# Two layers with attention, expert routing, recurrence and a squared-ReLU MLP

A Trainium2 kernel in raw Bass, and a series of changes to it. Each change is traced through the code, then its result is given.

The kernel keeps the 256 rows of `X` in SBUF and runs two layers on them: attention with a spatial gate and a mixture of 32 experts, then a recurrent mixer and an MLP whose activation is a squared ReLU, with a last normalisation. SP streams the large weights through the slots of `mem`, PE multiplies and transposes into the eight banks of `PS`, ACT applies the functions and some copies, and DVE does the elementwise work. Experts are handled in packs of four: `gather` collects the rows, `gate_up` and `down` run each expert, `combine_pack` multiplies `CT` by `Y` into the two `B_COMB` banks, and `add_pack` adds these to `X`. Explicit semaphores order the engines, mostly as running counts compared with a value computed from the pack, expert or block index. Buffers of later phases reuse the arena of earlier ones.

## The inputs

The reference program's inputs, by name, type and shape:

~~~text
x: float32 [1, 256, 1024]
attn_norm_g: float32 [1, 1024]
w_in: float32 [1, 1024, 2560]
sg_norm_g: float32 [1, 512]
w_spatial: float32 [1, 8, 128, 128]
b_spatial: float32 [1, 8, 128]
sb_out_norm_g: float32 [1, 512]
sg_out_norm_g: float32 [1, 512]
w_out: float32 [1, 1024, 1024]
ffn_norm_g: float32 [1, 1024]
w_router_group: float32 [1, 1024, 4]
b_router_group: float32 [1, 4]
w_router_expert: float32 [1, 4, 1024, 8]
b_router_expert: float32 [1, 4, 8]
w_gate: float32 [1, 4, 8, 1024, 512]
w_up: float32 [1, 4, 8, 1024, 512]
w_down: float32 [1, 4, 8, 512, 1024]
final_norm_g: float32 [1024]
g_mix_2: float32 [1, 1024]
w_in_2: float32 [1, 1024, 7168]
b_in_2: float32 [1, 7168]
conv_a_w_2: float32 [1, 31, 1024]
conv_a_b_2: float32 [1, 1024]
ln_g_2: float32 [1, 1024]
ln_b_2: float32 [1, 1024]
w_a_out_2: float32 [1, 1024, 1024]
conv_b_w_2: float32 [1, 4, 1536]
conv_b_b_2: float32 [1, 1536]
w_rg_a_2: float32 [1, 16, 96, 96]
b_rg_a_2: float32 [1, 1536]
w_rg_x_2: float32 [1, 16, 96, 96]
b_rg_x_2: float32 [1, 1536]
lam_2: float32 [1, 1536]
w_b_out_2: float32 [1, 1536, 1024]
w_o_2: float32 [1, 1024, 1024]
g_mlp_2: float32 [1, 1024]
w_1_2: float32 [1, 1024, 4096]
w_2_2: float32 [1, 4096, 1024]
g_final_2: float32 [1024]
~~~

## The kernel

This version passes the check below. Parts that the changes do not touch are left out, as marked.

~~~python
from contextlib import ExitStack
import numpy as np
import concourse.bass as bass
from concourse import mybir
F32 = mybir.dt.float32
I32 = mybir.dt.int32
ALU = mybir.AluOpType
ACT = mybir.ActivationFunctionType
AX_X = mybir.AxisListType.X
P = 128
T = 256
TT = T // P
D = 1024
KC = D // P
EPS = 1e-6
HEADS, HEAD_DIM = 8, 64
SB = HEADS * HEAD_DIM
GROUPS, EXPERTS_PER_GROUP = 4, 8
EXPERTS = GROUPS * EXPERTS_PER_GROUP
D_EXPERT = 512
SLOTS = 32
STRIPS = P // SLOTS
PACK = 4
PACKS = EXPERTS // PACK
F_STRIP = D_EXPERT // STRIPS
D_STRIP = D // STRIPS
EXTRA_MAX = 2 * T // SLOTS - 1
BLOCK = 512
SLOT_FLOATS = KC * BLOCK
RING = 6
IN1_BLOCKS = 5
OUT1_BLOCKS = 2
PRE = IN1_BLOCKS + OUT1_BLOCKS
D_RNN, RNN_HEAD = 1536, 96
RC = D_RNN // P
RG = 4
TAPS_A, TAPS_B = 31, 4
LRU_C = 8.0
D_FF = 4 * D
FC = D_FF // P
IN2_BLOCKS = 14
IN2_ORDER = [2, 3, 0, 1] + list(range(4, IN2_BLOCKS))
ZC = IN2_BLOCKS * 4
Z_GA, Z_VA, Z_XB, Z_GB, Z_SA, Z_SB = 0, 8, 16, 28, 40, 48
MASKED = -1e30
B_COMB, B_GATE, B_DOWN, B_TURN, B_GATHER = 0, 2, 4, 6, 7
V_BIN, V_CAB, V_LNG, V_LNB, V_CBB, V_BRA, V_BRX, V_LAM = 0, 56, 64, 72, 80, 92, 104, 116
def build(nc, A, out):
    ctx = ExitStack()
    with ctx:
        def sb(name, shape, dt=F32):
            return ctx.enter_context(nc.sbuf_tensor(name, shape, dt))
        def sem(name):
            return ctx.enter_context(nc.semaphore(name))
        ARENA = 17408
        mem = sb("mem", [P, RING * SLOT_FLOATS + ARENA])
        slot = [mem[:, s * SLOT_FLOATS:(s + 1) * SLOT_FLOATS] for s in range(RING)]
        def carver(start, end):
            at = [start]
            def carve(*shape):
                n = int(np.prod(shape))
                view = mem[:, at[0]:at[0] + n]
                at[0] += n
                assert at[0] <= end, (at[0], end)
                if len(shape) == 2:
                    view = view.rearrange("p (a b) -> p a b", a=shape[0])
                if len(shape) == 3:
                    view = view.rearrange("p (a b c) -> p a b c", a=shape[0], b=shape[1])
                return view
            return carve
        a0 = RING * SLOT_FLOATS
        aend = a0 + ARENA
        X = sb("X", [P, TT, D])
        HN = sb("HN", [P, TT, KC, P])
        HT = sb("HT", [P, KC, T])
# ... lines 76 to 89 left out
        VEC = sb("VEC", [P, P])
        CAW = sb("CAW", [P, TAPS_A * KC])
        CBW = sb("CBW", [P, TAPS_B * RC])
# ... lines 93 to 104 left out
        PS = ctx.enter_context(nc.psum_tensor("PS", [P, 8, 512], F32))
# ... lines 106 to 108 left out
        V, U, VG = c(TT, SB), c(TT, SB), c(TT, SB)
# ... lines 110 to 120 left out
        XG = c(KC, P)
        CT = c(T)
        silu, hid, hidT = c(2, P), c(2, P), c(2, P)
        Y = c(D)
        extra_f, extra_cmp = c(4, EXPERTS)[0:1], c(16, EXPERTS)[0:1]
        c = carver(4 * SLOT_FLOATS, aend)
        Z = c(ZC, T)
        CU = c(KC, T)
        VB, RB, AB = c(RC, T), c(RC, T), c(RC, T)
        bd_at = 4 * SLOT_FLOATS + (ZC * T + KC * T + 3 * RC * T)
        IB = HN[:, :, :, :].rearrange("p a b c -> p (a b c)")[:, 0:2 * 3 * T].rearrange("p (a b c) -> p a b c", a=2, b=3)
        BDA, BDX = (slot[s][:, 0:RG * 3 * 192].rearrange("p (g r n) -> p g r n", g=RG, r=3) for s in (0, 3))
        c = carver(4 * SLOT_FLOATS, aend)
        FT = c(FC // 2, T)
        fin = c(TT, D)
        x_loaded, small_loaded = sem("x_loaded"), sem("small_loaded")
        router_loaded, table_loaded = sem("router_loaded"), sem("table_loaded")
        bd_loaded = sem("bd_loaded")
        loaded = [sem(f"loaded{s}") for s in range(RING)]
        extra_loaded = [sem(f"extra_loaded{s}") for s in range(3)]
        b2_loaded = [sem(f"b2_loaded{s}") for s in range(4)]
        consts = sem("consts")
        pool_chain, dve_chain, act_chain = sem("pool_chain"), sem("dve_chain"), sem("act_chain")
# ... lines 144 to 151 left out
        qk_ps, qk_ready = sem("qk_ps"), sem("qk_ready")
        vug_ps, v_ready, gelu_ready = sem("vug_ps"), sem("v_ready"), sem("gelu_ready")
        vg_ready = sem("vg_ready")
        score_ps, att_abs, att_ln, att_sp = sem("score_ps"), sem("att_abs"), sem("att_ln"), sem("att_sp")
# ... lines 156 to 160 left out
        extra_ready = sem("extra_ready")
        sel_ready, gath_ps, xg_ready = sem("sel_ready"), sem("gath_ps"), sem("xg_ready")
        ct_ps, ct_ready = sem("ct_ps"), sem("ct_ready")
        gu_done, silu_ready, hid_ready = sem("gu_done"), sem("silu_ready"), sem("hid_ready")
        hidT_ps, hidT_ready, down_done = sem("hidT_ps"), sem("hidT_ready"), sem("down_done")
        y_act, y_dve, comb_ps = sem("y_act"), sem("y_dve"), sem("comb_ps")
        moe_done, moe_out = sem("moe_done"), sem("moe_out")
        x2_ready = sem("x2_ready")
        sel_made, first_ps, first_ready, slot_ranks = sem("sel_made"), sem("first_ps"), sem("first_ready"), sem("slot_ranks")
        tap_step, short_step = [sem(f"tap_step{i}") for i in range(2)], [sem(f"short_step{i}") for i in range(2)]
        w2_used = sem("w2_used")
        lru_square, lru_root, var_in, var_root = sem("lru_square"), sem("lru_root"), sem("var_in"), sem("var_root")
        z_ps, z_bank_free, z_ready = sem("z_ps"), sem("z_bank_free"), sem("z_ready")
# ... lines 174 to 179 left out
        o_ps, x3_ready = sem("o_ps"), sem("x3_ready")
        f_ps, f_relu, f_bank_free, f_ready = sem("f_ps"), sem("f_relu"), sem("f_bank_free"), sem("f_ready")
        mlp_ps, x4_ready = sem("mlp_ps"), sem("x4_ready")
        fin_ready, stored = sem("fin_ready"), sem("stored")
        x_d = A["x"][0].rearrange("(a p) d -> p a d", p=P)
        out_d = out[0].rearrange("(a p) d -> p a d", p=P)
        def by_pk(w):
            return w.rearrange("(p k) n -> p k n", k=KC)
        def by_kp(w):
            return w.rearrange("(k p) n -> p k n", p=P)
        w_in1, w_out1 = by_pk(A["w_in"][0]), by_pk(A["w_out"][0])
        wg_d = A["w_gate"][0].rearrange("g e (p k) n -> (g e) p (k n)", k=KC)
        wu_d = A["w_up"][0].rearrange("g e (p k) n -> (g e) p (k n)", k=KC)
        wd_d = A["w_down"][0].rearrange("g e (k p) n -> (g e) p k n", p=P)
        w_in2 = by_pk(A["w_in_2"][0])
        wa_d, wb_d, wo_d = by_kp(A["w_a_out_2"][0]), by_kp(A["w_b_out_2"][0]), by_kp(A["w_o_2"][0])
        w1_d, w2_d = by_pk(A["w_1_2"][0]), by_kp(A["w_2_2"][0])
        def chunked(s, n):
            return slot[s][:, 0:SLOT_FLOATS // n * n].rearrange("p (k n) -> p k n", n=n)
        b2 = [(w_in2[:, :, b * BLOCK:(b + 1) * BLOCK], 1 + n % 2) for n, b in enumerate(IN2_ORDER)]
        L_B, L_A, L_O, L_F = 14, 18, 20, 22
        b2 += [(wb_d[:, :, 256 * n:256 * (n + 1)], (3 + n) % 4) for n in range(4)]
        b2 += [(wa_d[:, :, BLOCK * n:BLOCK * (n + 1)], (3 + n) % 4) for n in range(2)]
        b2 += [(wo_d[:, :, BLOCK * n:BLOCK * (n + 1)], (1 + n) % 4) for n in range(2)]
        for half in range(2):
            b2 += [(w1_d[:, :, BLOCK * n:BLOCK * (n + 1)], (3 + n) % 4) for n in range(4 * half, 4 * half + 4)]
            b2 += [(w2_d[:, 4 * n:4 * n + 4, :], (3 + n) % 4) for n in range(4 * half, 4 * half + 4)]
        def b2_arrivals(n):
            return 16 * sum(b2[m][1] == b2[n][1] for m in range(n + 1))
        def b2_used_up(n):
            if n < L_B:
                return z_ps, 4 * (n + 1)
            if n < L_A:
                return y_ps, 2 * (n - L_B + 1)
            if n < L_O:
                return y_ps, KC + 4 * (n - L_A + 1)
            if n < L_F:
                return o_ps, 2 * (n - L_O + 1)
            half, b = (n - L_F) // 8, (n - L_F) % 8
            return (f_ps, 16 * half + 4 * (b + 1)) if b < 4 else (w2_used, 4 * half + b - 3)
        def pre_count(n):
            return 16 * (n // RING + 1)
        block = ctx.enter_context(nc.Block())
        @block.sync
        def _(sp):
            sp.dma_start(X[:, 0, :], x_d[:, 0, :]).then_inc(x_loaded, 16)
            sp.dma_start(X[:, 1, :], x_d[:, 1, :]).then_inc(x_loaded, 16)
            for n in range(PRE):
                if n >= RING:
                    sp.wait_ge(qk_ps, 4)
                w, b = (w_in1, n) if n < IN1_BLOCKS else (w_out1, n - IN1_BLOCKS)
                sp.dma_start(chunked(n % RING, BLOCK), w[:, :, b * BLOCK:(b + 1) * BLOCK]).then_inc(loaded[n % RING], 16)
            def load_expert(e, i):
                for part, w in enumerate((wg_d, wu_d)):
                    s = (PRE + 3 * i + part) % RING
                    sp.dma_start(slot[s], w[bass.ds(e, 1)].rearrange("e p n -> p (e n)")).then_inc(loaded[s], 16)
            def load_down(e, i):
                s = (PRE + 3 * i + 2) % RING
                sp.dma_start(chunked(s, D), wd_d[bass.ds(e, 1)].rearrange("e p k n -> p (e k) n")).then_inc(loaded[s], 16)
            sp.wait_ge(qk_ps, 8)
            sp.wait_ge(vug_ps, 2)
# ... lines 241 to 256 left out
            with sp.Fori(0, EXTRA_MAX) as j:
                with sp.If(j < n_extra):
                    e = sp.value_load(extra_i[0:1, 1, bass.ds(j, 1)], min_val=0, max_val=EXPERTS - 1)
                    sp.wait_ge(down_done, j + (EXPERTS - 1))
                    for part, w in enumerate((wg_d, wu_d)):
                        sp.dma_start(slot[1 + part], w[bass.ds(e, 1)].rearrange("e p n -> p (e n)")).then_inc(extra_loaded[part], 16)
                    sp.dma_start(chunked(3, D), wd_d[bass.ds(e, 1)].rearrange("e p k n -> p (e k) n")).then_inc(extra_loaded[2], 16)
            sp.wait_ge(down_done, n_extra + EXPERTS)
            last = {}
            for n, (src, s) in enumerate(b2):
# ... lines 267 to 272 left out
                dst = slot[s][:, 0:src.shape[1] * width].rearrange("p (k n) -> p k n", n=width)
                sp.dma_start(dst, src).then_inc(b2_loaded[s], 16)
            for tt in range(TT):
                sp.wait_ge(fin_ready, tt + 1)
# ... lines 277 to 279 left out
        def _(pool):
            done = [0]
            def link(ins):
                done[0] += 1
                ins.then_inc(pool_chain, 1)
                pool.wait_ge(pool_chain, done[0])
            def triangle(m, inside, outside, compare, row, col, base=0):
                link(nc.gpsimd.memset(m[:, :], inside))
                nc.gpsimd.affine_select(out=m[:, :], in_=m[:, :], compare_op=compare, fill=outside, base=base,
                                        pattern=[[col, P]], channel_multiplier=row).then_inc(consts, 1)
# ... lines 290 to 301 left out
            nc.gpsimd.tensor_copy(iota_s[:, :], iota_i[:, :]).then_inc(consts, 1)
            pool.wait_ge(moe_done, 1)
            link(nc.gpsimd.memset(BDA[:, :, :, :], 0.0))
            link(nc.gpsimd.memset(BDX[:, :, :, :], 0.0))
# ... lines 306 to 316 left out
        N_BD = 12
        N_CONST = 11
        N_SMALL = 8
        @block.scalar
        def _(act):
            done = [0]
            def link(ins):
                done[0] += 1
                ins.then_inc(act_chain, 1)
                act.wait_ge(act_chain, done[0])
            def vec(v):
                return v.rearrange("(p k) -> p k", k=KC)
            half = P // 2
            act.dma_start(gains[:, G_ATTN, :], vec(A["attn_norm_g"][0])).then_inc(small_loaded, 16)
            act.dma_start(wsp, A["w_spatial"][0].rearrange("h t s -> t h s")).then_inc(small_loaded, 16)
            act.dma_start(bsp[0:HEADS], A["b_spatial"][0]).then_inc(small_loaded, 16)
            act.dma_start(sgn_g, A["sg_norm_g"].partition_broadcast(P).rearrange("p a n -> p (a n)")).then_inc(small_loaded, 16)
            act.dma_start(gains[0:half, G_MIX, :], vec(A["sb_out_norm_g"][0])).then_inc(small_loaded, 16)
            act.dma_start(gains[half:P, G_MIX, :], vec(A["sg_out_norm_g"][0])).then_inc(small_loaded, 16)
            act.dma_start(gains[:, G_MIX2, :], vec(A["g_mix_2"][0])).then_inc(small_loaded, 16)
            act.dma_start(gains[:, G_MLP2, :], vec(A["g_mlp_2"][0])).then_inc(small_loaded, 16)
            act.dma_start(gains[:, G_FFN, :], vec(A["ffn_norm_g"][0])).then_inc(router_loaded, 16)
            act.dma_start(wr_group[:, :, :], by_pk(A["w_router_group"][0])).then_inc(router_loaded, 16)
# ... lines 340 to 344 left out
            def rows128(v):
                return v.rearrange("(c p) -> c p", p=P)
# ... lines 347 to 358 left out
            def add_squares(rows_, col, scratch):
                link(nc.scalar.activation(scratch, rows_, ACT.Square, accum_out=ss[:, col:col + 1]))
            def rms(name, col, n, width):
                nc.scalar.activation(rstd[:, col:col + n], ss[:, col:col + n], ACT.Sqrt, scale=1.0 / width,
                                     bias=eps[:, :]).then_inc(rms_ready[name], 1)
            def row_squares(name, col):
                for tt in range(TT):
                    add_squares(X[:, tt, :], col + tt, square)
                rms(name, col, TT, D)
# ... lines 368 to 379 left out
            for n in range(2, 6):
                act.wait_ge(vug_ps, n + 1)
                dst = (U if n < 4 else VG)[:, n % 2, :]
                nc.scalar.activation(dst, PS[:, 4 + n % 4, :], ACT.Gelu_apprx_tanh).then_inc(gelu_ready, 1)
            act.wait_ge(gelu_ready, 4)
            for tt in range(TT):
                add_squares(VG[:, tt, :], 2 + tt, square[:, 0:SB])
            rms("vg", 2, TT, SB)
            def att_log(h):
                act.wait_ge(score_ps, h + 1)
                if h >= 2:
                    act.wait_ge(att_sp, h - 1)
                e = att_e[:, h % 2, :]
                link(nc.scalar.activation(e, PS[:, h % 2, 0:3 * P], ACT.Abs))
                link(nc.scalar.activation(e, e, ACT.Exp, scale=-1.0))
                nc.scalar.activation(e, e, ACT.Ln, bias=1.0).then_inc(att_ln, 1)
            def att_weights(h):
                act.wait_ge(att_x, h + 1)
                nc.scalar.activation(att_a[:, h % 2, :], att_a[:, h % 2, :], ACT.Exp).then_inc(att_exp, 1)
# ... lines 399 to 404 left out
            for half_n, (rows_, ready) in enumerate(((ao, ao_ready), (so, so_ready))):
                act.wait_ge(ready, TT)
                for tt in range(TT):
                    add_squares(rows_[:, tt, :], 4 + 2 * half_n + tt, square[:, 0:SB])
            rms("mix", 4, 2 * TT, SB)
            act.wait_ge(tables_turned, 1)
# ... lines 411 to 413 left out
            act.wait_ge(x_ready, 4)
            row_squares("ffn", 8)
            act.wait_ge(r_exp_in, 1)
            nc.scalar.activation(r_a[:, :, 0:GROUPS + 1], r_a[:, :, 0:GROUPS + 1], ACT.Exp).then_inc(r_exp, 1)
            def turn_combine(pack):
                act.wait_ge(ct_ps, pack + 1)
                act.wait_ge(comb_ps, 4 * pack)
                nc.scalar.activation(CT, PS[:, B_GATHER, 0:T], ACT.Copy).then_inc(ct_ready, 1)
            def gate(e, i):
                act.wait_ge(gu_done, e + 1)
                nc.scalar.activation(silu[:, i % 2, :], PS[:, B_GATE + i % 2, 0:P], ACT.Silu).then_inc(silu_ready, 1)
            def hidden_turned(e, i):
                act.wait_ge(hidT_ps, e + 1)
                nc.scalar.activation(hidT[:, i % 2, :], PS[:, B_TURN, 0:P], ACT.Copy).then_inc(hidT_ready, 1)
            def collect(e, i):
                act.wait_ge(down_done, e + 1)
                for j in range(2):
                    ins = nc.scalar.activation(Y[SLOTS * i:SLOTS * (i + 1), D_STRIP * j:D_STRIP * (j + 1)],
                                               PS[SLOTS * j:SLOTS * (j + 1), B_DOWN + i % 2, 0:D_STRIP], ACT.Copy)
                ins.then_inc(y_act, 1)
# ... lines 434 to 445 left out
            with act.Fori(0, EXTRA_MAX) as j:
                with act.If(j < n_extra):
# ... lines 448 to 450 left out
                    collect(j + EXPERTS, 0)
            act.wait_ge(moe_done, 1)
            row_squares("first", 10)
            act.wait_ge(tables_ready, 3)
# ... lines 455 to 459 left out
            def z_block_pair(pair):
                for i in range(8):
                    act.wait_ge(z_ps, 8 * pair + (i + 1))
                    nc.scalar.activation(Z[:, bass.ds(8 * pair + i, 1), :].rearrange("p a t -> p (a t)"), PS[:, i % 4, 0:T], ACT.Identity,
                                         bias=VEC[:, bass.ds(8 * pair + i, 1)]).then_inc(z_bank_free, 1)
            act.wait_ge(tables_ready, 3)
            with act.Fori(0, 2) as pair:
# ... lines 467 to 502 left out
                                     scale=VEC[:, V_LNG + k:V_LNG + k + 1]).then_inc(a_ready, 1)
            act.wait_ge(x3_ready, 4)
            row_squares("mlp2", 14)
            with act.Fori(0, 2) as half_n:
                for i in range(FC // 2):
                    act.wait_ge(f_ps, (FC // 2) * half_n + (i + 1))
                    nc.scalar.activation(FT[:, i, :], PS[:, 4 + i % 4, 0:T], ACT.Relu).then_inc(f_bank_free, 1)
            for tt in range(TT):
                act.wait_ge(x4_ready, 2 * tt + 2)
                add_squares(X[:, tt, :], tt, fin[:, tt, :])
            rms("last", 0, TT, D)
        @block.vector
        def _(dve):
            done = [0]
            def link(ins):
                done[0] += 1
                ins.then_inc(dve_chain, 1)
                dve.wait_ge(dve_chain, done[0])
            def inverse_rms(name, col, n):
                dve.wait_ge(rms_ready[name], 1)
                link(nc.vector.reciprocal(rstd[:, col:col + n], rstd[:, col:col + n]))
            def permuted(tt):
                return HN[:, tt, :, :].rearrange("p k q -> p q k")
            def plain(v):
                return v.rearrange("p (q k) -> p q k", k=KC)
            def normalise(name, col):
                inverse_rms(name, col, TT)
                for tt in range(TT):
                    nc.vector.tensor_scalar(permuted(tt), plain(X[:, tt, :]), rstd[:, col + tt:col + tt + 1], None,
                                            ALU.mult).then_inc(rows[name], 1)
            def apply_gain(name, g, free=None, credits=0):
                for n in range(4):
                    tt, half = n // 2, n % 2
                    dve.wait_ge(turned[name], n + 1)
                    ks = slice(4 * half, 4 * half + 4)
                    ins = nc.vector.tensor_tensor(HT[:, ks, tt * P:(tt + 1) * P], PS[:, 4 + n, :].rearrange("p (k t) -> p k t", k=4),
                                                  gains[:, g, ks].unsqueeze(2).broadcast_to((P, 4, P)), ALU.mult)
                    ins.then_inc(hT_ready[name], 1)
            dve.wait_ge(consts, N_CONST)
            for n in range(2):
                dve.wait_ge(wsp_turned, n + 1)
                nc.vector.tensor_tensor(wspT[:, 4 * n:4 * n + 4, :], PS[:, n, :].rearrange("p (k t) -> p k t", k=4),
                                        upto[:, :].unsqueeze(1).broadcast_to((P, 4, P)), ALU.mult).then_inc(wspT_ready, 1)
            dve.wait_ge(wsp_turned, 3)
            nc.vector.tensor_copy(bspT, PS[:, 2, 0:HEADS]).then_inc(wspT_ready, 1)
            normalise("attn", 0)
            apply_gain("attn", G_ATTN)
# ... lines 550 to 556 left out
            def att_softplus(h):
                dve.wait_ge(att_ln, h + 1)
                s = att_s[:, h % 2, :]
                link(nc.vector.scalar_tensor_tensor(s, PS[:, h % 2, 0:3 * P], 0.0, att_e[:, h % 2, :], ALU.max, ALU.add))
                diagonal = s.rearrange("p (b q) -> p b q", b=3)[:, 0:3:2, :]
                nc.vector.tensor_tensor(diagonal, diagonal, before[:, :].unsqueeze(1).broadcast_to((P, 2, P)), ALU.mult).then_inc(att_sp, 1)
# ... lines 563 to 571 left out
            for h in range(HEADS):
                att_softplus(h)
                att_masked(h)
            dve.wait_ge(av_done, HEADS)
            for tt in range(TT):
                nc.vector.tensor_copy(ao[:, tt, :], PS[:, 2 + tt, :]).then_inc(ao_ready, 1)
# ... lines 578 to 584 left out
            for tt in range(TT):
                for half_n, src in enumerate((ao, so)):
                    nc.vector.tensor_scalar(permuted(tt)[:, 64 * half_n:64 * half_n + 64, :], plain(src[:, tt, :]),
                                            rstd[:, 4 + 2 * half_n + tt:5 + 2 * half_n + tt], None, ALU.mult).then_inc(rows["mix"], 1)
            apply_gain("mix", G_MIX)
            for n in range(4):
# ... lines 591 to 602 left out
            def over(v, n):
                return v.broadcast_to((P, TT, n))
            def first_max(values, n, top, onehot, tmp, places):
                link(nc.vector.tensor_reduce(top, values, AX_X, ALU.max))
                link(nc.vector.tensor_tensor(tmp, values, over(top, n), ALU.is_lt))
                link(nc.vector.scalar_tensor_tensor(tmp, tmp, 64.0, places, ALU.mult, ALU.add))
                link(nc.vector.tensor_reduce(place, tmp, AX_X, ALU.min))
                link(nc.vector.tensor_tensor(onehot, places, over(place, n), ALU.is_equal))
# ... lines 611 to 649 left out
            def select(first, e0, n_experts, w):
                rk, cb = rank[:, :, e0], combine[:, :, e0]
                for tt in range(TT):
# ... lines 653 to 656 left out
                    ins = nc.vector.tensor_tensor(two, one, cb[:, tt].unsqueeze(2).broadcast_to((P, n_experts, SLOTS)), ALU.mult)
                return ins
            select(iota_s[:, :], slice(0, PACK), PACK, None).then_inc(sel_ready, 1)
            def take_gathered(pack):
                for r in range(2):
                    dve.wait_ge(gath_ps, 2 * pack + (r + 1))
                    ks = slice(4 * r, 4 * r + 4)
                    nc.vector.tensor_tensor(XG[:, ks, :], PS[:, B_GATHER, :].rearrange("p (k s) -> p k s", k=4),
                                            gains[:, G_FFN, ks].unsqueeze(2).broadcast_to((P, 4, P)), ALU.mult).then_inc(xg_ready, 1)
            take_gathered(0)
            dve.wait_ge(count_ps, 1)
            link(nc.vector.tensor_copy(extra_f[:, 0, :], PS[0:1, B_DOWN + 1, 0:EXPERTS]))
            link(nc.vector.tensor_scalar(extra_f[:, 1, :], extra_f[:, 0, :], float(SLOTS), None, ALU.is_gt))
            for k in range(2, T // SLOTS):
                link(nc.vector.scalar_tensor_tensor(extra_f[:, 1, :], extra_f[:, 0, :], float(SLOTS * k), extra_f[:, 1, :], ALU.is_gt, ALU.add))
            link(nc.vector.memset(extra_f[:, 2, :], 1.0))
            link(nc.vector.tensor_tensor_scan(extra_f[:, 3, :], extra_f[:, 2, :], extra_f[:, 1, :], 0.0, ALU.mult, ALU.add))
# ... lines 674 to 678 left out
            link(nc.vector.tensor_tensor(extra_cmp[:, :, :], extra_cmp[:, :, :], sums.unsqueeze(1).broadcast_to((1, 16, EXPERTS)), ALU.mult))
            link(nc.vector.tensor_reduce(extra_row[:, 2, :], extra_cmp[:, :, :], AX_X, ALU.max))
            link(nc.vector.tensor_tensor(extra_row[:, 2, :], tiles, extra_row[:, 2, :], ALU.subtract))
            link(nc.vector.tensor_scalar(extra_row[:, 2, :], extra_row[:, 2, :], 1.0, float(SLOTS), ALU.add, ALU.mult))
            link(nc.vector.tensor_scalar(extra_row[:, 0, :], tiles, 0.0, sums[:, EXPERTS - 1:EXPERTS], ALU.mult, ALU.add))
            nc.vector.tensor_copy(extra_i[:, :, :], extra_row[:, :, :]).then_inc(extra_ready, 1)
            def hidden(e, i):
                dve.wait_ge(silu_ready, e + 1)
                nc.vector.tensor_tensor(hid[:, i % 2, :], silu[:, i % 2, :], PS[:, B_GATE + i % 2, P:2 * P], ALU.mult).then_inc(hid_ready, 1)
            def collect(e, i):
                dve.wait_ge(down_done, e + 1)
                for j in range(2, 4):
                    ins = nc.vector.tensor_copy(Y[SLOTS * i:SLOTS * (i + 1), D_STRIP * j:D_STRIP * (j + 1)],
                                                PS[SLOTS * j:SLOTS * (j + 1), B_DOWN + i % 2, 0:D_STRIP])
                ins.then_inc(y_dve, 1)
            def add_pack(pack):
                for n in range(4):
                    half, tt = slice((n // 2) * BLOCK, (n // 2 + 1) * BLOCK), n % 2
                    dve.wait_ge(comb_ps, 4 * pack + (n + 1))
                    nc.vector.tensor_tensor(X[:, tt, half], X[:, tt, half], PS[:, B_COMB + n % 2, :], ALU.add).then_inc(moe_out, 1)
            def select_loop(base, first, e0, n_experts):
                rk, cb = rank[:, :, e0], combine[:, :, e0]
                for tt in range(TT):
                    one = sel[:, tt, 0:n_experts * SLOTS].rearrange("p (e s) -> p e s", e=n_experts)
                    nc.vector.tensor_tensor(one, rk[:, tt].unsqueeze(2).broadcast_to((P, n_experts, SLOTS)),
                                            first.unsqueeze(1).broadcast_to((P, n_experts, SLOTS)), ALU.is_equal).then_inc(sel_made, 1)
                dve.wait_ge(sel_made, base + TT)
                for tt in range(TT):
                    one = sel[:, tt, 0:n_experts * SLOTS].rearrange("p (e s) -> p e s", e=n_experts)
                    two = selw[:, tt, 0:n_experts * SLOTS].rearrange("p (e s) -> p e s", e=n_experts)
                    ins = nc.vector.tensor_tensor(two, one, cb[:, tt].unsqueeze(2).broadcast_to((P, n_experts, SLOTS)), ALU.mult)
                ins.then_inc(sel_ready, 1)
            with dve.Fori(0, PACKS - 1) as pack:
                e = PACK * pack
                hidden(e, 0)
# ... lines 714 to 728 left out
            add_pack(PACKS - 1)
            dve.wait_ge(gath_ps, 2 * PACKS)
            dve.wait_ge(ct_ps, PACKS)
            link(nc.vector.memset(sel, 0.0))
            link(nc.vector.memset(selw, 0.0))
            dve.wait_ge(first_ps, 1)
            nc.vector.tensor_copy(first_rank[:, :], PS[:, B_DOWN + 1, 0:16]).then_inc(first_ready, 1)
            dve.wait_ge(first_ready, 1)
            n_extra = dve.value_load(extra_i[0:1, 0, 0:1], min_val=0, max_val=EXTRA_MAX)
            with dve.Fori(0, EXTRA_MAX) as j:
                with dve.If(j < n_extra):
                    e = dve.value_load(extra_i[0:1, 1, bass.ds(j, 1)], min_val=0, max_val=EXPERTS - 1)
                    dve.wait_ge(gath_ps, 2 * j + 2 * PACKS)
                    dve.wait_ge(ct_ps, j + PACKS)
                    nc.vector.tensor_scalar(rank_iota[:, :], iota_s[:, :], first_rank[:, bass.ds(j, 1)], None, ALU.add).then_inc(slot_ranks, 1)
                    dve.wait_ge(slot_ranks, j + 1)
                    select_loop(TT * j + TT * (PACKS - 1), rank_iota[:, :], bass.ds(e, 1), 1)
                    take_gathered(j + PACKS)
                    hidden(j + EXPERTS, 0)
                    collect(j + EXPERTS, 0)
                    add_pack(j + PACKS)
            dve.wait_ge(moe_out, 4 * n_extra + 4 * PACKS)
            dve.sem_inc(moe_done, 1)
            dve.wait_ge(tables_ready, 3)
            lam = VEC[:, V_LAM:V_LAM + RC]
            inverse_rms("first", 10, TT)
            for tt in range(TT):
                nc.vector.scalar_tensor_tensor(X[:, tt, :], X[:, tt, :], rstd[:, 10 + tt:11 + tt], g_first[:, :], ALU.mult, ALU.mult).then_inc(x2_ready, 1)
            dve.wait_ge(lam_ln, 1)
            link(nc.vector.tensor_scalar(sp8[:, 1, :], lam, -1.0, 0.0, ALU.mult, ALU.max))
            link(nc.vector.tensor_tensor(sp8[:, 1, :], sp8[:, 1, :], sp8[:, 0, :], ALU.add))
            link(nc.vector.tensor_scalar(sp8[:, 2, :], sp8[:, 1, :], LRU_C, None, ALU.mult))
# ... lines 761 to 839 left out
            for n in range(4):
                dve.wait_ge(o_ps, n + 1)
                half = slice((n // 2) * BLOCK, (n // 2 + 1) * BLOCK)
                nc.vector.tensor_tensor(X[:, n % 2, half], X[:, n % 2, half], PS[:, n, :], ALU.add).then_inc(x3_ready, 1)
            dve.wait_ge(x3_ready, 4)
            normalise("mlp2", 14)
            apply_gain("mlp2", G_MLP2)
            dve.wait_ge(hT_ready["mlp2"], 4)
            dve.sem_inc(f_bank_free, 4)
            with dve.Fori(0, 2) as half_n:
                for b in range(4):
                    dve.wait_ge(f_bank_free, 16 * half_n + (4 * b + 8))
                    f4 = FT[:, 4 * b:4 * b + 4, :]
                    nc.vector.tensor_tensor(f4, f4, f4, ALU.mult).then_inc(f_ready, 1)
            for n in range(4):
                dve.wait_ge(mlp_ps, 1)
                half = slice((n % 2) * BLOCK, (n % 2 + 1) * BLOCK)
                nc.vector.tensor_copy(X[:, n // 2, half], PS[:, 2 * (n % 2) + n // 2, :]).then_inc(x4_ready, 1)
            inverse_rms("last", 0, TT)
            for tt in range(TT):
                nc.vector.scalar_tensor_tensor(fin[:, tt, :], X[:, tt, :], rstd[:, tt:tt + 1], g_last[:, :], ALU.mult, ALU.mult).then_inc(fin_ready, 1)
        @block.tensor
        def _(pe):
            def turn_rows(name):
                for n in range(4):
                    tt, half = n // 2, n % 2
                    if n % 2 == 0:
                        pe.wait_ge(rows[name], (tt + 1) * (2 if name == "mix" else 1))
                    for k in range(4):
                        ins = nc.tensor.transpose(PS[:, 4 + n, k * P:(k + 1) * P], HN[:, tt, 4 * half + k, :], ident[:, :])
                    ins.then_inc(turned[name], 1)
            pe.wait_ge(consts, N_CONST)
            pe.wait_ge(small_loaded, 16 * N_SMALL)
            for n in range(2):
                for k in range(4):
                    ins = nc.tensor.transpose(PS[:, n, k * P:(k + 1) * P], wsp[:, 4 * n + k, :], ident[:, :])
                ins.then_inc(wsp_turned, 1)
            nc.tensor.transpose(PS[:, 2, 0:HEADS], bsp[0:HEADS], ident[0:HEADS, 0:HEADS]).then_inc(wsp_turned, 1)
            turn_rows("attn")
            pe.wait_ge(hT_ready["attn"], 4)
            pe.wait_ge(wspT_ready, 3)
            for n in range(8):
                if n % 4 == 0:
# ... lines 883 to 898 left out
            def scores(h):
                if h >= 2:
                    pe.wait_ge(att_x, h - 1)
                k, q = kT[:, h // 2, :], qT[:, h, :]
                nc.tensor.matmul(PS[:, h % 2, 0:T], k[:, 0:P], q, start=True, stop=False, skip_group_check=True)
                nc.tensor.matmul(PS[:, h % 2, T:T + P], k[:, P:T], q[:, P:T], start=False, stop=False,
                                 skip_group_check=True).then_inc(score_ps, 1)
            def later_keys(h):
                pe.wait_ge(att_sp, h + 1)
                s = att_s[:, h % 2, :]
                nc.tensor.matmul(PS[:, h % 2, 0:T], tri_neg[:, :], s[:, 0:T], start=False, stop=False, skip_group_check=True)
                nc.tensor.matmul(PS[:, h % 2, P:T], neg_ones[:, :], s[:, T:T + P], start=False, stop=False, skip_group_check=True)
                nc.tensor.matmul(PS[:, h % 2, T:T + P], tri_neg[:, :], s[:, T:T + P], start=False, stop=True,
                                 skip_group_check=True).then_inc(att_ps, 1)
            def weighted_values(h):
                pe.wait_ge(att_exp, h + 1)
                a, cols = att_a[:, h % 2, :], slice(h * HEAD_DIM, (h + 1) * HEAD_DIM)
                nc.tensor.matmul(PS[:, 2, cols], a[:, 0:P], V[:, 0, cols], start=True, stop=True)
                nc.tensor.matmul(PS[:, 3, cols], a[:, P:T], V[:, 0, cols], start=True, stop=False)
                nc.tensor.matmul(PS[:, 3, cols], a[:, T:T + P], V[:, 1, cols], start=False, stop=True).then_inc(av_done, 1)
            pe.wait_ge(qk_ready, 8)
            pe.wait_ge(v_ready, TT)
            scores(0)
            for h in range(HEADS):
                if h + 1 < HEADS:
                    scores(h + 1)
                later_keys(h)
                if h >= 1:
                    weighted_values(h - 1)
            weighted_values(HEADS - 1)
            pe.wait_ge(gelu_ready, 4)
            for tt in range(TT):
                pe.wait_ge(vg_ready, tt + 1)
                for h in range(HEADS):
                    cols = slice(h * HEAD_DIM, (h + 1) * HEAD_DIM)
                    ins = nc.tensor.matmul(PS[:, 4 + tt, cols], wspT[:, h, :], VG[:, tt, cols], start=True, stop=True)
                ins.then_inc(sgu_ps, 1)
            pe.wait_ge(table_loaded, 16 * 13)
            at = 0
            for raw, n in ((vec_raw, P), (caw_raw[:, 0, :], P), (caw_raw[:, 1, :], TAPS_A * KC - P), (cbw_raw, TAPS_B * RC)):
                ins = nc.tensor.transpose(PS[:, 0, at:at + n], raw[0:n], ident[0:n, 0:n])
                at += n
            ins.then_inc(tables_turned, 1)
# ... lines 942 to 970 left out
            def gather(pack):
                pe.wait_ge(sel_ready, pack + 1)
                pe.wait_ge(ct_ready, pack)
                for r in range(2):
                    pe.wait_ge(xg_ready, 2 * pack + r)
                    for k in range(4):
                        for tt in range(TT):
                            ins = nc.tensor.matmul(PS[:, B_GATHER, k * P:(k + 1) * P], HN[:, tt, 4 * r + k, :], sel[:, tt, :],
                                                   start=tt == 0, stop=tt == TT - 1)
                    ins.then_inc(gath_ps, 1)
                pe.wait_ge(xg_ready, 2 * pack + 2)
                for tt in range(TT):
                    ins = nc.tensor.transpose(PS[:, B_GATHER, tt * P:(tt + 1) * P], selw[:, tt, :], ident[:, :])
                ins.then_inc(ct_ps, 1)
# ... lines 985 to 992 left out
            def turn_hidden(e, i):
                pe.wait_ge(hid_ready, e + 1)
                nc.tensor.transpose(PS[:, B_TURN, 0:P], hid[:, i % 2, :], ident[:, :]).then_inc(hidT_ps, 1)
            def down(e, s, i):
                pe.wait_ge(hidT_ready, e + 1)
# ... lines 998 to 1004 left out
            def combine_pack(pack, y_count):
                pe.wait_ge(y_act, y_count)
                pe.wait_ge(y_dve, y_count)
                pe.wait_ge(ct_ready, pack + 1)
                for n in range(4):
                    half, tt = n // 2, n % 2
                    pe.wait_ge(moe_out, 4 * pack + max(n - 1, 0))
                    nc.tensor.matmul(PS[:, B_COMB + n % 2, :], CT[:, tt * P:(tt + 1) * P], Y[:, half * BLOCK:(half + 1) * BLOCK],
                                     start=True, stop=True).then_inc(comb_ps, 1)
            def expert_slots(i):
                return [(PRE + 3 * i + part) % RING for part in range(3)]
            def expert_gate_up(pack, i):
                s = expert_slots(i)
                if i == 0:
                    pe.wait_ge(xg_ready, 2 * pack + 2)
                for part in range(2):
                    pe.wait_ge(loaded[s[part]], 32 * pack + 16 * ((PRE + 3 * i + part) // RING + 1))
                gate_up(s[0], i)
            def expert_down(pack, i):
                turn_hidden(PACK * pack + i, i)
                s = expert_slots(i)[2]
                pe.wait_ge(loaded[s], 32 * pack + 16 * ((PRE + 3 * i + 2) // RING + 1))
                pe.wait_ge(extra_ready, 1)
                down(PACK * pack + i, s, i)
            def residual_first():
                for n in range(4):
                    half, tt = n // 2, n % 2
                    nc.tensor.matmul(PS[:, n, :], ident[:, :], X[:, tt, half * BLOCK:(half + 1) * BLOCK], start=True, stop=False,
                                     skip_group_check=True)
            gather(0)
            with pe.Fori(0, PACKS - 1) as pack:
                expert_gate_up(pack, 0)
                for i in range(PACK):
                    if i + 1 < PACK:
                        expert_gate_up(pack, i + 1)
                    else:
                        gather(pack + 1)
                    expert_down(pack, i)
                combine_pack(pack, PACK * pack + PACK)
            expert_gate_up(PACKS - 1, 0)
            for i in range(PACK):
                if i + 1 < PACK:
                    expert_gate_up(PACKS - 1, i + 1)
                expert_down(PACKS - 1, i)
            combine_pack(PACKS - 1, EXPERTS)
            pe.wait_ge(extra_ready, 1)
# ... lines 1051 to 1053 left out
            with pe.Fori(0, EXTRA_MAX) as j:
                with pe.If(j < n_extra):
                    gather(j + PACKS)
                    for part in range(2):
                        pe.wait_ge(extra_loaded[part], 16 * j + 16)
                    pe.wait_ge(xg_ready, 2 * j + (2 * PACKS + 2))
                    gate_up(1, 0)
                    turn_hidden(j + EXPERTS, 0)
# ... lines 1062 to 1066 left out
            def z_block_pair(pair):
                for b in range(2):
                    pe.wait_ge(b2_loaded[1 + b], 16 * pair + 16)
                    for i in range(4):
                        pe.wait_ge(z_bank_free, 8 * pair + (4 * b + i + 1))
# ... lines 1072 to 1101 left out
            for n in range(KC):
                if n % 2 == 0:
                    pe.wait_ge(b2_loaded[b2[L_B + n // 2][1]], b2_arrivals(L_B + n // 2))
                if n >= 2:
                    pe.wait_ge(y_bank_free, n - 1)
# ... lines 1107 to 1112 left out
            for n in range(KC):
                if n % 4 == 0:
                    pe.wait_ge(b2_loaded[b2[L_A + n // 4][1]], b2_arrivals(L_A + n // 4))
                pe.wait_ge(y_bank_free, KC + n - 1)
                w = chunked(b2[L_A + n // 4][1], BLOCK)
# ... lines 1118 to 1122 left out
            for n in range(4):
                half, tt = n // 2, n % 2
                pe.wait_ge(b2_loaded[b2[L_O + half][1]], b2_arrivals(L_O + half))
                w = chunked(b2[L_O + half][1], BLOCK)
                for k in range(KC):
                    ins = nc.tensor.matmul(PS[:, n, :], Z[:, Z_SA + k, tt * P:(tt + 1) * P], w[:, k, :], start=k == 0, stop=k == KC - 1)
                ins.then_inc(o_ps, 1)
            turn_rows("mlp2")
            pe.wait_ge(hT_ready["mlp2"], 4)
            residual_first()
            with pe.Fori(0, 2) as half:
                for b in range(4):
                    s = b2[L_F + b][1]
                    pe.wait_ge(b2_loaded[s], 32 * half + b2_arrivals(L_F + b))
                    for i in range(4):
                        pe.wait_ge(f_bank_free, 16 * half + (4 * b + i + 1))
                        for k in range(KC):
                            ins = nc.tensor.matmul(PS[:, 4 + i, 0:T], chunked(s, BLOCK)[:, k, i * P:(i + 1) * P], HT[:, k, :],
                                                   start=k == 0, stop=k == KC - 1)
                        ins.then_inc(f_ps, 1)
                for b in range(4):
                    s = b2[L_F + 4 + b][1]
                    pe.wait_ge(b2_loaded[s], 32 * half + b2_arrivals(L_F + 4 + b))
                    pe.wait_ge(f_ready, 4 * half + (b + 1))
                    for k in range(4):
                        for n in range(4):
                            h, tt = n // 2, n % 2
                            ins = nc.tensor.matmul(PS[:, n, :], FT[:, 4 * b + k, tt * P:(tt + 1) * P],
                                                   chunked(s, D)[:, k, h * BLOCK:(h + 1) * BLOCK], start=False, stop=False, skip_group_check=True)
                    ins.then_inc(w2_used, 1)
            nc.tensor.matmul(PS[:, 3, 0:2], zeros[:, :], zeros[:, 0:2], start=False, stop=True, skip_group_check=True).then_inc(mlp_ps, 1)
_INS = [
# ... lines 1155 to 1160 left out
def kernel(**inputs):
# ... lines 1162 to 1167 left out
    for name in _INS:
        a = _np.ascontiguousarray(inputs[name])
        arrays[f"in_{name}"] = a
        args[name] = nc.dram_tensor(f"in_{name}", a.shape, _mybir.dt.from_np(a.dtype), kind="ExternalInput").ap()
    out = nc.dram_tensor("out", (1, T, D), _mybir.dt.float32, kind="ExternalOutput").ap()
# ... lines 1173 to 1176 left out
~~~

## The check

Each version is built for the chip and then run in the instruction-level simulator with its race detector on. The run must end, and the outputs must be finite and agree with the reference within bounds. A version can fail by a data race (a PSUM bank conflict among them), a semaphore race, a deadlock, NaN or inf, wrong values, a read of memory that it has not written, or a refusal by the build. The simulator fills memory that was never written with NaN and refuses most reads of bytes that still belong to an earlier tile.

## Change 1, to the kernel above

~~~diff
--- before.py
+++ after.py
@@ -417,7 +417,7 @@
             nc.scalar.activation(r_a[:, :, 0:GROUPS + 1], r_a[:, :, 0:GROUPS + 1], ACT.Exp).then_inc(r_exp, 1)
             def turn_combine(pack):
                 act.wait_ge(ct_ps, pack + 1)
-                act.wait_ge(comb_ps, 4 * pack)
+                act.wait_ge(comb_ps, 4 * pack + 1)
                 nc.scalar.activation(CT, PS[:, B_GATHER, 0:T], ACT.Copy).then_inc(ct_ready, 1)
             def gate(e, i):
                 act.wait_ge(gu_done, e + 1)
~~~

The change makes `turn_combine` wait for `comb_ps` to reach `4 * pack + 1` instead of `4 * pack` before it copies into `CT`. Two things are to be checked: whether `comb_ps` can reach `4 * pack + 1` before `ct_ready` reaches `pack + 1`, and whether the matmuls of the pack before have finished reading `CT` when the copy overwrites it.

`turn_combine` raises `ct_ready` on its copy into `CT`, and that copy stands behind `act.wait_ge(comb_ps, 4 * pack + 1)`. `comb_ps` is raised by the matmuls of `combine_pack`, one count each, four per pack. These matmuls stand behind `pe.wait_ge(ct_ready, pack + 1)`. For pack 0, ACT needs `comb_ps` at 1, while PE needs `ct_ready` at 1 before the first matmul that could raise it. The count cannot come first.

The four matmuls of the preceding pack read `CT` and bring `comb_ps` to `4 * pack`. An increment attached to an engine instruction fires on completion, as the PSUM page of the Trainium skill states. The value `4 * pack` therefore already means that the old `CT` has been read. The added count names a matmul that reads the new `CT`.

The circle closes in pack 0. `comb_ps` is 0, ACT waits for PE's first combining matmul, and PE's wait for `ct_ready` needs the ACT copy. DVE cannot break it, since `add_pack(0)` also waits for `comb_ps` to reach 1. A `gate` placed behind ACT's wait cannot raise `silu_ready` either, which stops DVE in `hidden` and PE in `turn_hidden` even before `combine_pack`. The program deadlocks.

Verdict: it deadlocks.

Result: the version deadlocked.

~~~text
DeadlockException: Deadlock detected!
simulate(): machine quiescent with 13 timeline(s) still parked — deadlock:
  Core 0: DVE waits for ACT, ACT waits for PE, PE waits for DVE.
  The program has branches, so an instruction said to be still to come may never run.
  Core 0: DVE is stuck at I-1272 (TensorTensor, kernel.py:687): silu_ready (Sem182) is 0 and must be >= 1. ACT I-461 (Activation, kernel.py:424) would add 1, but comes 2 instructions after I-459, where ACT is stuck; 4 more instructions would add to it.
  Core 0: ACT is stuck at I-459 (Activation, kernel.py:421): comb_ps (Sem189) is 0 and must be >= 1. PE I-3487 (Matmult, kernel.py:1012) would add 1, but c
~~~

## Change 2, to the kernel above

~~~diff
--- before.py
+++ after.py
@@ -131,7 +131,7 @@
         IB = HN[:, :, :, :].rearrange("p a b c -> p (a b c)")[:, 0:2 * 3 * T].rearrange("p (a b c) -> p a b c", a=2, b=3)
         BDA, BDX = (slot[s][:, 0:RG * 3 * 192].rearrange("p (g r n) -> p g r n", g=RG, r=3) for s in (0, 3))
         c = carver(4 * SLOT_FLOATS, aend)
-        FT = c(FC // 2, T)
+        FT = c(FC, T)
         fin = c(TT, D)
         x_loaded, small_loaded = sem("x_loaded"), sem("small_loaded")
         router_loaded, table_loaded = sem("router_loaded"), sem("table_loaded")
@@ -197,13 +197,12 @@
         def chunked(s, n):
             return slot[s][:, 0:SLOT_FLOATS // n * n].rearrange("p (k n) -> p k n", n=n)
         b2 = [(w_in2[:, :, b * BLOCK:(b + 1) * BLOCK], 1 + n % 2) for n, b in enumerate(IN2_ORDER)]
-        L_B, L_A, L_O, L_F = 14, 18, 20, 22
+        L_B, L_A, L_O, L_1, L_2 = 14, 18, 20, 22, 30
         b2 += [(wb_d[:, :, 256 * n:256 * (n + 1)], (3 + n) % 4) for n in range(4)]
         b2 += [(wa_d[:, :, BLOCK * n:BLOCK * (n + 1)], (3 + n) % 4) for n in range(2)]
         b2 += [(wo_d[:, :, BLOCK * n:BLOCK * (n + 1)], (1 + n) % 4) for n in range(2)]
-        for half in range(2):
-            b2 += [(w1_d[:, :, BLOCK * n:BLOCK * (n + 1)], (3 + n) % 4) for n in range(4 * half, 4 * half + 4)]
-            b2 += [(w2_d[:, 4 * n:4 * n + 4, :], (3 + n) % 4) for n in range(4 * half, 4 * half + 4)]
+        b2 += [(w1_d[:, :, BLOCK * n:BLOCK * (n + 1)], (3 + n) % 4) for n in range(8)]
+        b2 += [(w2_d[:, 4 * n:4 * n + 4, :], (3 + n) % 4) for n in range(8)]
         def b2_arrivals(n):
             return 16 * sum(b2[m][1] == b2[n][1] for m in range(n + 1))
         def b2_used_up(n):
@@ -213,10 +212,11 @@
                 return y_ps, 2 * (n - L_B + 1)
             if n < L_O:
                 return y_ps, KC + 4 * (n - L_A + 1)
-            if n < L_F:
+            if n < L_1:
                 return o_ps, 2 * (n - L_O + 1)
-            half, b = (n - L_F) // 8, (n - L_F) % 8
-            return (f_ps, 16 * half + 4 * (b + 1)) if b < 4 else (w2_used, 4 * half + b - 3)
+            if n < L_2:
+                return f_ps, 4 * (n - L_1 + 1)
+            return w2_used, n - L_2 + 1
         def pre_count(n):
             return 16 * (n // RING + 1)
         block = ctx.enter_context(nc.Block())
@@ -506,7 +506,8 @@
             with act.Fori(0, 2) as half_n:
                 for i in range(FC // 2):
                     act.wait_ge(f_ps, (FC // 2) * half_n + (i + 1))
-                    nc.scalar.activation(FT[:, i, :], PS[:, 4 + i % 4, 0:T], ACT.Relu).then_inc(f_bank_free, 1)
+                    nc.scalar.activation(FT[:, bass.ds((FC // 2) * half_n + i, 1), :].rearrange("p a t -> p (a t)"), PS[:, 4 + i % 4, 0:T],
+                                         ACT.Relu).then_inc(f_bank_free, 1)
             for tt in range(TT):
                 act.wait_ge(x4_ready, 2 * tt + 2)
                 add_squares(X[:, tt, :], tt, fin[:, tt, :])
@@ -846,11 +847,10 @@
             apply_gain("mlp2", G_MLP2)
             dve.wait_ge(hT_ready["mlp2"], 4)
             dve.sem_inc(f_bank_free, 4)
-            with dve.Fori(0, 2) as half_n:
-                for b in range(4):
-                    dve.wait_ge(f_bank_free, 16 * half_n + (4 * b + 8))
-                    f4 = FT[:, 4 * b:4 * b + 4, :]
-                    nc.vector.tensor_tensor(f4, f4, f4, ALU.mult).then_inc(f_ready, 1)
+            with dve.Fori(0, FC // 4) as blk:
+                dve.wait_ge(f_bank_free, 4 * blk + 8)
+                f4 = FT[:, bass.ds(4 * blk, 4), :]
+                nc.vector.tensor_tensor(f4, f4, f4, ALU.mult).then_inc(f_ready, 1)
             for n in range(4):
                 dve.wait_ge(mlp_ps, 1)
                 half = slice((n % 2) * BLOCK, (n % 2 + 1) * BLOCK)
@@ -1129,20 +1129,21 @@
                 ins.then_inc(o_ps, 1)
             turn_rows("mlp2")
             pe.wait_ge(hT_ready["mlp2"], 4)
-            residual_first()
             with pe.Fori(0, 2) as half:
                 for b in range(4):
-                    s = b2[L_F + b][1]
-                    pe.wait_ge(b2_loaded[s], 32 * half + b2_arrivals(L_F + b))
+                    s = b2[L_1 + b][1]
+                    pe.wait_ge(b2_loaded[s], 16 * half + b2_arrivals(L_1 + b))
                     for i in range(4):
                         pe.wait_ge(f_bank_free, 16 * half + (4 * b + i + 1))
                         for k in range(KC):
                             ins = nc.tensor.matmul(PS[:, 4 + i, 0:T], chunked(s, BLOCK)[:, k, i * P:(i + 1) * P], HT[:, k, :],
                                                    start=k == 0, stop=k == KC - 1)
                         ins.then_inc(f_ps, 1)
+            residual_first()
+            with pe.Fori(0, 2) as half:
                 for b in range(4):
-                    s = b2[L_F + 4 + b][1]
-                    pe.wait_ge(b2_loaded[s], 32 * half + b2_arrivals(L_F + 4 + b))
+                    s = b2[L_2 + b][1]
+                    pe.wait_ge(b2_loaded[s], 16 * half + b2_arrivals(L_2 + b))
                     pe.wait_ge(f_ready, 4 * half + (b + 1))
                     for k in range(4):
                         for n in range(4):
~~~

The change gives `FT` all `FC` chunks, runs every `w1_d` block before any `w2_d` block, and moves `residual_first` between the two loops. Two things are to be checked: whether each `b2_loaded` wait names the arrival of the block its matmuls read, and whether the second loop's matmuls read, in each half, the chunks of `FT` that belong to their `w2_d` rows.

The new tail of `b2` gives `w1_d` blocks 0 to 7, then `w2_d` blocks 0 to 7, the slots `(3 + n) % 4`. Blocks `b` and `b + 4` of one table share a slot and lie one arrival of 16 apart. `b2_arrivals(L_1 + b)` and `b2_arrivals(L_2 + b)` count the first of the two, and `16 * half` adds the second. Each wait names the block that its matmuls read.

ACT stores ReLU results at `(FC // 2) * half_n + i`, so all 32 chunks of `FT` are filled, and DVE squares them four at a time for `FC // 4` trips. In half 1 the slots hold `w2_d` blocks 4 to 7, that is row chunks 16 to 31. The matmul beside them reads `FT[:, 4 * b + k, tt * P:(tt + 1) * P]`, with `b` and `k` each from 0 to 3 and no term in `half`. Both halves read chunks 0 to 15.

Rows 2048 to 4095 of the second weight are thus multiplied by activations 0 to 2047. The sums go into banks 0 to 3, then `X` and the output, with wrong values.

Verdict: it gives wrong values.

Result: the version gave wrong values.

~~~text
output 0 (1, 256, 1024): relative error 8.977e-01 (under 2e-2 is asked for); farthest at (0, 74, 879): -98.98387145996094 for -4.707930564880371
~~~

## Change 3, to the kernel above

~~~diff
--- before.py
+++ after.py
@@ -131,7 +131,7 @@
         IB = HN[:, :, :, :].rearrange("p a b c -> p (a b c)")[:, 0:2 * 3 * T].rearrange("p (a b c) -> p a b c", a=2, b=3)
         BDA, BDX = (slot[s][:, 0:RG * 3 * 192].rearrange("p (g r n) -> p g r n", g=RG, r=3) for s in (0, 3))
         c = carver(4 * SLOT_FLOATS, aend)
-        FT = c(FC // 2, T)
+        FT = c(FC, T)
         fin = c(TT, D)
         x_loaded, small_loaded = sem("x_loaded"), sem("small_loaded")
         router_loaded, table_loaded = sem("router_loaded"), sem("table_loaded")
~~~

The change doubles the first dimension of `FT` from `FC // 2` to `FC`, which moves `fin` further up the arena. Two things are to be checked: whether `FT` and `fin` together still end within `aend`, and whether the bytes that `fin` now covers hold nothing of `Z` or another buffer that is still to be read when `fin` is written.

`SLOT_FLOATS` is 4096, so the carver for `FT` starts at 16384 and `aend` is 24576 plus 17408, or 41984. `FT` with 32 chunks of 256 ends at 24576, and `fin` with 2048 floats ends at 26624. Both fit. The printed loops use `FT` chunks 0 to 15 only, so the added chunks are never read unwritten.

`Z` also starts at 16384, so `fin` now covers its chunks 32 to 39. The printed output projection reads `Z[:, Z_SA + k, tt * P:(tt + 1) * P]`, chunks 40 to 47, which begin at 26624. The `b2` loads go to slots 0 to 3, below 16384.

ACT writes `fin` first, as scratch in `add_squares(X[:, tt, :], tt, fin[:, tt, :])`, after `x4_ready` reaches 2. Those DVE copies stand behind `mlp_ps`, raised by PE's last matmul. Matmuls complete in program order, and the ACT and DVE queues are strict FIFO, as the PSUM page of the Trainium skill says. Earlier PE and DVE reads of these bytes, as `Z` or as an older buffer, are therefore over, and so are ACT's, since PE's last matmul also stands behind PE's waits for `f_bank_free`, which ACT's later ReLU instructions raise. DVE's final write follows `rms_ready["last"]`, hence ACT's scratch.

Verdict: it passes the check.

Result: the version passed the check.
